# A change to a kernel

A Trainium2 kernel in Tile. Each change is traced through the code before it is run; then its result is given, and at the end why.

## The inputs

From the reference program:

~~~python
D_MODEL = 1024
BATCH = 1
SEQ = 1024
DEPTH = 2
CONV_WIDTH_MIX = D_MODEL // 2
CONV_GROUPS = 8
CONV_K = 3
DIFF_HEADS = 4
DIFF_HEAD_DIM = 64
DIFF_WIDTH = DIFF_HEADS * 2 * DIFF_HEAD_DIM
IN_WIDTH = 3 * CONV_WIDTH_MIX + 3 * DIFF_WIDTH
SPLITS = [CONV_WIDTH_MIX, 2 * CONV_WIDTH_MIX, 3 * CONV_WIDTH_MIX,
          3 * CONV_WIDTH_MIX + DIFF_WIDTH, 3 * CONV_WIDTH_MIX + 2 * DIFF_WIDTH]
Q_BLOCK = 128
ROPE_THETA = 10000.0
SUBLN_EPS = 1e-5
RWKV_HEAD = 64
RWKV_HEADS = D_MODEL // RWKV_HEAD
LORA_DECAY = 64
LORA_AAA = 64
LORA_MV = 32
LORA_GATE = 160
GN_EPS = 64e-5
D_FF = 2816
FFN_CONV_K = 3
DN_ALPHA = (2 * DEPTH) ** 0.25
DN_BETA = (8 * DEPTH) ** -0.25
LN_EPS = 1e-5
N_EVEN = (DEPTH + 1) // 2
N_ODD = DEPTH // 2
kernel_name = 'hybrid_shortconv_diffattn_rwkv7_deepnorm'
~~~

The reference program's inputs, by name, type and shape:

~~~text
x: float32 [1, 1024, 1024]
ev_w_in: float32 [1, 1024, 3072]
ev_conv_w: float32 [1, 3, 512]
ev_lam_q1: float32 [1, 64]
ev_lam_k1: float32 [1, 64]
ev_lam_q2: float32 [1, 64]
ev_lam_k2: float32 [1, 64]
ev_subln_g: float32 [1, 128]
ev_w_out: float32 [1, 1024, 1024]
rw_mix: float32 [1, 6, 1024]
rw_w_r: float32 [1, 1024, 1024]
rw_w_k: float32 [1, 1024, 1024]
rw_w_v: float32 [1, 1024, 1024]
rw_w_o: float32 [1, 1024, 1024]
rw_w0: float32 [1, 1024]
rw_w1: float32 [1, 1024, 64]
rw_w2: float32 [1, 64, 1024]
rw_a0: float32 [1, 1024]
rw_a1: float32 [1, 1024, 64]
rw_a2: float32 [1, 64, 1024]
rw_g1: float32 [1, 1024, 160]
rw_g2: float32 [1, 160, 1024]
rw_k_k: float32 [1, 1024]
rw_k_a: float32 [1, 1024]
rw_r_k: float32 [1, 16, 64]
rw_gn_g: float32 [1, 1024]
rw_gn_b: float32 [1, 1024]
rw_v0: float32 [0, 1024]
rw_v1: float32 [0, 1024, 32]
rw_v2: float32 [0, 32, 1024]
ffn_w_up: float32 [2, 1024, 5632]
ffn_conv_w: float32 [2, 3, 5632]
ffn_conv_b: float32 [2, 5632]
ffn_w_down: float32 [2, 2816, 1024]
ln1_g: float32 [2, 1024]
ln1_b: float32 [2, 1024]
ln2_g: float32 [2, 1024]
ln2_b: float32 [2, 1024]
~~~

## The kernel

This version passes the check below. Parts that the changes do not touch are left out, as marked.

~~~python
import itertools
import math
from contextlib import ExitStack
import numpy as np
import concourse.bass as bass
import concourse.tile as tile
from concourse import mybir
from concourse._compat import with_exitstack
F32 = mybir.dt.float32
F32R = mybir.dt.float32r
AF = mybir.ActivationFunctionType
ALU = mybir.AluOpType
AX = mybir.AxisListType
P = 128
T = 1024
D = 1024
KT = D // P
FF = 2816
NC = FF // P
ALPHA = 4.0 ** 0.25
LN_EPS = 1e-5
GN_EPS = 64e-5
SUB_EPS = 1e-5
LAM_INIT = 0.8 - 0.6 * math.exp(-0.0)
DECAY_C = math.exp(-0.5)
NEG = -1.0e30
AHEAD = 1500
LEAD = 2
FILL0 = (1, 1, 1, 1, 2, 2, 2, 2)
LOADS = (2, 0, 0, 6)
OPS = (1, 2, 2, 2, 0, 2, 2, 3)
FILL2 = (1, 1, 1, 1, 2, 2, 2, 2)
FILL3 = (3, 2, 1, 0, 0, 0, 0, 0)
_cols = {}
_n = 0
for _name, _w in (
    ("conv", 12), ("subg", 1),
    ("f0w", 132), ("f0b", 44), ("f1w", 132), ("f1b", 44),
    ("mix", 48), ("w0", 8), ("a0", 8), ("kk", 8), ("ka", 8), ("rk", 8), ("gng", 8), ("gnb", 8),
    ("l0g", 8), ("l0b", 8), ("l1g", 8), ("l1b", 8), ("l2g", 8), ("l2b", 8),
):
    _cols[_name] = (_n, _w)
    _n += _w
NPAR = _n
class Kern:
    def __init__(self, ctx, tc, ins, out):
        self.ctx, self.tc, self.nc = ctx, tc, tc.nc
        self.ins, self.out = ins, out
        nc = self.nc
        self.uid = 0
        self.pu = ctx.enter_context(tc.tile_pool(name="pu", bufs=40))
        self.pw = ctx.enter_context(tc.tile_pool(name="pw", bufs=6))
        self.pr = ctx.enter_context(tc.tile_pool(name="pr", bufs=2))
        self.ph = ctx.enter_context(tc.tile_pool(name="ph", bufs=2))
        self.ps = ctx.enter_context(tc.tile_pool(name="ps", bufs=4))
        self.pc = ctx.enter_context(tc.tile_pool(name="pc", bufs=1))
        self.pA = ctx.enter_context(tc.tile_pool(name="pA", bufs=2, space=bass.MemoryType.PSUM))
        self.pB = ctx.enter_context(tc.tile_pool(name="pB", bufs=4, space=bass.MemoryType.PSUM))
        self.pd = ctx.enter_context(tc.tile_pool(name="pd", bufs=1, space=bass.MemoryType.DRAM))
        self.par = self.pc.tile([P, NPAR], F32, name="par")
        self.ident = self.pc.tile([P, P], F32, name="ident")
        self.mhalf = self.pc.tile([P, 16], F32, name="mhalf")
        nc.vector.memset(self.mhalf, -0.5)
    def nm(self, s):
        self.uid += 1
        return f"{s}_{self.uid}"
    def U(self, s="u", dt=F32, shape=(P, 1024)):
        return self.pu.tile(list(shape), dt, tag="u", name=self.nm(s))
    def W(self, s="w", dt=F32R):
        return self.pw.tile([P, 1024], dt, tag="w", name=self.nm(s))
    def RAW(self, s="raw"):
        return self.pr.tile([P, 1024], F32, tag="raw", name=self.nm(s))
    def H(self, s="h"):
        return self.ph.tile([P, 512], F32, tag="h", name=self.nm(s))
    def S(self, w, s="s", tag=None, bufs=None):
        kw = {"bufs": bufs} if bufs else {}
        return self.ps.tile([P, w], F32, tag=tag or f"s{w}", name=self.nm(s), **kw)
    def A(self, s="psA"):
        return self.pA.tile([P, 1024], F32, tag="A", name=self.nm(s))
    def B(self, s="psB"):
        return self.pB.tile([P, 512], F32, tag="B", name=self.nm(s))
    def pc_(self, name, i=0):
        o, w = _cols[name]
        return self.par[:, o + i:o + i + 1]
    def split(self, raw, hi, lo):
        self.nc.scalar.copy(hi, raw)
        self.nc.vector.tensor_sub(lo, raw, hi.bitcast(F32))
    def load_split(self, src, alloc, s="w"):
        raw = self.RAW()
        self.nc.sync.dma_start(raw, src)
        hi, lo = alloc(s + "h", F32R), alloc(s + "l", F32R)
        self.split(raw, hi, lo)
        return hi, lo
    def load_split2(self, src, alloc, s="w", eng=None):
        raw = self.U(s + "r")
        self.nc.sync.dma_start(raw, src)
        hi, lo = alloc(s + "h", F32R), alloc(s + "l", F32R)
        if eng is None:
            self.nc.scalar.copy(hi, raw)
        else:
            eng.tensor_copy(hi, raw)
        self.nc.vector.tensor_sub(lo, raw, hi.bitcast(F32))
        return hi, lo
    def mm3(self, ps, ah, al, bh, bl, first, last):
        nc = self.nc
        nc.tensor.matmul(ps, ah, bh, start=first, stop=False)
        nc.tensor.matmul(ps, ah, bl, start=False, stop=False)
        nc.tensor.matmul(ps, al, bh, start=False, stop=last)
    def split_half(self, src, s="x"):
        t = self.U(s, F32R)
        self.nc.scalar.copy(t[:, :512], src)
        self.nc.vector.tensor_sub(t[:, 512:], src, t[:, :512].bitcast(F32))
        return t
    def col_tile(self, ps, wh, wl, xs, h):
        for kt in range(KT):
            ks = slice(kt * P, kt * P + P)
            x = xs[h][kt]
            self.mm3(ps, wh[:, ks], wl[:, ks], x[:, :512], x[:, 512:], kt == 0, kt == KT - 1)
    def ln_stats(self, r):
        nc = self.nc
        st = self.S(12, "bst")
        for j in range(2):
            nc.vector.bn_stats(st[:, j * 6:j * 6 + 6], r[:, j * 512:j * 512 + 512])
        mv = self.S(2, "mv")
        nc.vector.bn_aggr(mv, st)
        rs = self.S(1, "rstd")
        nc.gpsimd.tensor_scalar(rs, mv[:, 1:2], 1.0, LN_EPS, ALU.mult, ALU.add)
        nc.gpsimd.tensor_tensor(rs, rs, self.mhalf[:, 0:1], op=ALU.pow)
        return mv, rs
    def ln_norm(self, r):
        mv, rs = self.ln_stats(r)
        self.nc.vector.tensor_scalar(r, r, mv[:, 0:1], rs, ALU.subtract, ALU.mult)
        return r
    def bc_row(self, src_row, scale=None):
        t = self.U("bc")
        self.nc.sync.dma_start(t, src_row.broadcast_to([P, D]))
        if scale is not None:
            self.nc.gpsimd.tensor_scalar(t, t, scale, 0.0, ALU.mult, ALU.add)
        return t
    def ln_affine(self, dst, z, gbc, bbc, eng):
        eng.tensor_tensor(dst, z, gbc, op=ALU.mult)
        eng.tensor_tensor(dst, dst, bbc, op=ALU.add)
    def to_channels(self, zs, half, gname, bname, xs=None, xf=None):
        nc = self.nc
        hs = slice(half * 512, half * 512 + 512)
        for kt in range(KT):
            ps = self.B("tp")
            for j in range(4):
                nc.tensor.transpose(ps[:, j * P:j * P + P], zs[j][:, kt * P:kt * P + P], self.ident)
            dst = xf[kt][:, hs] if xf is not None else self.H("xfull")
            nc.scalar.activation(dst, ps, AF.Identity, bias=self.pc_(bname, kt), scale=self.pc_(gname, kt))
            if xs is not None:
                x = self.U("x", F32R)
# ... lines 154 to 156 left out
    def ffn(self, l, xs, acc, tail):
# ... lines 158 to 161 left out
        for gi, grp in enumerate(groups):
            gt, wd = [], []
            for c in grp:
                wd.append(self.load_split(wdn[l, c], self.U, "wd"))
                cv = []
                for part in range(2):
# ... lines 168 to 172 left out
                    cc = self.U("cv")
                    nc.scalar.activation(cc, ps, AF.Identity, bias=self.pc_(bname, ct), scale=self.pc_(wname, 88 + ct))
                    nc.vector.scalar_tensor_tensor(cc[:, 1:], ps[:, :T - 1], self.pc_(wname, 44 + ct), cc[:, 1:], ALU.mult, ALU.add)
                    nc.vector.scalar_tensor_tensor(cc[:, 2:], ps[:, :T - 2], self.pc_(wname, ct), cc[:, 2:], ALU.mult, ALU.add)
                    if part == 0:
                        nc.scalar.activation(cc, cc, AF.Silu)
# ... lines 179 to 195 left out
    def make_tail(self, gi, bi, row, mode):
        nc = self.nc
        res = {"acc": [], "z": []}
        def tail(t, r):
            if t == 0:
                res["g"], res["b"] = (self.bc_row(x, None if mode == "out" else ALPHA) for x in row)
            z = self.ln_norm(r)
            if mode == "out":
                o = self.U("o")
                self.ln_affine(o, z, res["g"], res["b"], nc.vector if t >= 5 else nc.gpsimd)
                nc.sync.dma_start(self.out[t * P:t * P + P, :], o)
                return
            if t == 0:
                if mode == "hl":
                    res["xs"] = [[], []]
                else:
                    res["xf"] = [self.U("xf") for _ in range(KT)]
            res["z"].append(z)
            an = self.U("acc")
            self.ln_affine(an, z, res["g"], res["b"], nc.gpsimd)
            if mode == "f32":
                nc.sync.dma_start(res["spill"][t], an)
            else:
                res["acc"].append(an)
            if t % 4 == 3:
# ... lines 221 to 223 left out
    def out_proj(self, w, yhl, resid, tail, in_w=(0, 1, 7), eng=None):
        nc = self.nc
        ws = []
        for kt in range(KT):
            ws.append(self.load_split2(w[kt], self.W if kt in in_w else self.U, "wo", eng))
            yield
        for t in range(8):
# ... lines 231 to 243 left out
    def mixer0(self, then):
        nc, ins = self.nc, self.ins
        win = ins["win"]
        load_w = lambda ct: self.load_split(win[ct], self.W, "wi")
        first = [self.load_split2(win[12 + 4 * which], self.W, "wi") for which in range(2)]
        xs = [[], []]
        for kt in range(KT):
# ... lines 251 to 254 left out
            if kt == 0:
                nc.sync.dma_start(self.par, ins["par"])
                nc.sync.dma_start(self.ident, ins["ident"])
        cosT = self.U("cos")
        sinT = self.U("sin")
        mneg = self.pc.tile([P, P], F32, tag="sq", name="mneg")
        ones = self.pc.tile([P, 1], F32, name="ones")
# ... lines 262 to 265 left out
        subg = self.pc.tile([P, 1], F32, name="subg")
        nc.gpsimd.tensor_scalar(subg, self.pc_("subg"), 1.0 - LAM_INIT, 0.0, ALU.mult, ALU.add)
        lam = self.pc.tile([P, 4], F32, name="lam")
        def make_lam():
            lamt = self.H("lam")
            lamv = lamt[:, 0:256].rearrange("p (a b) -> p a b", b=64)
            nc.sync.dma_start(lamv, ins["lam"].broadcast_to([P, 4, 64]))
            lp = lamt[:, 256:384].rearrange("p (a b) -> p a b", b=64)
            nc.vector.tensor_mul(lp[:, 0, :], lamv[:, 0, :], lamv[:, 1, :])
            nc.vector.tensor_mul(lp[:, 1, :], lamv[:, 2, :], lamv[:, 3, :])
            nc.vector.tensor_reduce(lam[:, 0:2], lp, axis=AX.X, op=ALU.add)
            nc.scalar.activation(lam[:, 0:2], lam[:, 0:2], AF.Exp)
            nc.vector.tensor_sub(lam[:, 2:3], lam[:, 0:1], lam[:, 1:2])
            nc.vector.tensor_scalar(lam[:, 3:4], lam[:, 2:3], 1.0, LAM_INIT, ALU.mult, ALU.add)
        qk, vt = {}, {}
        yb = [None] * 4
        yS = [self.pd.tile([P, T], F32, name=f"yS{i}") for i in range(KT - 1)]
        def proj_half(w, h):
            ps = self.B("pj")
            self.col_tile(ps, w[0], w[1], xs, h)
            return ps
        def evac_qk(f, ps, h, which):
            nc.scalar.activation(f[:, h * 512:h * 512 + 512], ps, AF.Copy, scale=0.125 if which == 0 else 1.0)
        def rope(hd, which, f):
            rot = self.U("qr")
            for b in range(2):
                nc.sync.dma_start(rot[b * 64:b * 64 + 32, :], f[b * 64 + 32:b * 64 + 64, :])
                nc.sync.dma_start(rot[b * 64 + 32:b * 64 + 64, :], f[b * 64:b * 64 + 32, :])
            nc.vector.tensor_mul(f, f, cosT)
            nc.vector.tensor_mul(rot, rot, sinT)
            nc.vector.tensor_add(f, f, rot)
            hi, lo = self.U("qh", F32R), self.U("ql", F32R)
            self.split(f, hi, lo)
            qk[hd, which] = (hi, lo)
        def qk_unit(hd, which):
            w = load_w(12 + which * 4 + hd)
            f = self.U("qf")
            for h in range(2):
                evac_qk(f, proj_half(w, h), h, which)
                if h == 1:
                    rope(hd, which, f)
                yield
        def v_unit(hd):
# ... lines 309 to 313 left out
            for h in range(2):
# ... lines 315 to 317 left out
                for j in range(4):
                    t = h * 4 + j
                    nc.tensor.transpose(ps[:, j * P:j * P + P], f[:, t * P:t * P + P], self.ident)
                hi, lo = vt[hd]
                nc.scalar.copy(hi[:, hs], ps)
# ... lines 323 to 347 left out
        def scores(hd, i):
            L = (i + 1) * P
# ... lines 350 to 401 left out
        def norm_stats(hd, ts):
            sq = self.U("sq")
            v = slice(ts[0] * P, ts[-1] * P + P)
            nc.scalar.activation(sq[:, v], yb[hd][:, v], AF.Square)
            ps = self.B("ss")
            for t in ts:
                nc.tensor.matmul(ps[:, t:t + 1], sq[:, t * P:t * P + P], ones, start=True, stop=True)
            rs = self.S(8, "rs")
            v = slice(ts[0], ts[-1] + 1)
            nc.vector.tensor_scalar(rs[:, v], ps[:, v], 1.0 / P, SUB_EPS, ALU.mult, ALU.add)
            nc.gpsimd.tensor_tensor(rs[:, v], rs[:, v], self.mhalf[:, v], op=ALU.pow)
            return rs
        def norm_apply(hd, ts, rs):
            n = len(ts)
            for h in range(0, n, 4):
                m = min(4, n - h)
                ps = self.B("rb")
                for j in range(m):
                    t = ts[h + j]
                    nc.tensor.transpose(ps[:, j * P:j * P + P], rs[:, t:t + 1].broadcast_to([P, P]), self.ident)
                v = yb[hd][:, ts[h] * P:(ts[h] + m) * P]
                nc.vector.scalar_tensor_tensor(v, v, subg, ps[:, :m * P], ALU.mult, ALU.mult)
        ys = [{}, {}]
        y3 = []
        def operands(h):
            for kt in (0, 1, 2, 4, 5, 6, 3):
                f = self.RAW("yf")
                nc.sync.dma_start(f[:, :512], yS[kt][:, h * 512:h * 512 + 512])
                ys[h][kt] = self.split_half(f[:, :512], "y")
                yield
        def operand3(ts):
            if not y3:
                y3.extend(self.U("y3", F32R) for _ in range(2))
            v = slice(ts[0] * P, ts[-1] * P + P)
            self.split(yb[3][:, v], y3[0][:, v], y3[1][:, v])
        def get(kt, t):
            if kt == KT - 1:
                return tuple(y[:, t * P:t * P + P] for y in y3)
            y, o = ys[t // 4][kt], (t % 4) * P
            return y[:, o:o + P], y[:, 512 + o:512 + o + P]
        def drain(gen, n=1000):
            for _ in range(n):
                if next(gen, self) is self:
                    return
        def seq(*gens):
            for g in gens:
                yield from g
# ... lines 449 to 451 left out
        pss = [[self.B("pj") for _ in range(2)] for _ in range(2)]
        for kt in range(KT):
            ks = slice(kt * P, kt * P + P)
            for h in range(2):
                x = xs[h][kt]
                for which in range(2):
                    wh, wl = first[which]
                    self.mm3(pss[which][h], wh[:, ks], wl[:, ks], x[:, :512], x[:, 512:], kt == 0, kt == KT - 1)
        for which in range(2):
            for h in range(2):
                evac_qk(fs[which], pss[which][h], h, which)
        for which in range(2):
            drain(unit, 1)
# ... lines 465 to 467 left out
        after = then(get)
# ... lines 469 to 472 left out
        def follow(hd, i, p):
# ... lines 474 to 477 left out
            values(hd, qp)
            ts = [2 * qp, 2 * qp + 1] if hd == 3 else list(range(8)) if qp == 3 else None
            if ts:
                rs = norm_stats(hd, ts)
                def apply():
                    norm_apply(hd, ts, rs)
                    if hd == 3:
                        operand3(ts)
                    else:
                        nc.sync.dma_start(yS[4 + hd], yb[hd])
                late.append(apply)
        plan = [FILL0] * 2 + [FILL2, FILL3]
        for hd in range(4):
            for i in range(8):
# ... lines 492 to 499 left out
                if hd == 3:
                    drain(after, LOADS[i] if i < 4 else 4)
                    drain(ops, OPS[i])
        follow(*prev)
# ... lines 504 to 507 left out
    def rwkv(self, xf, then):
# ... lines 509 to 512 left out
        der = pc.tile([P, 80], F32, name="der")
        nc.vector.tensor_scalar(der[:, 0:48], par[:, mixo:mixo + 48], -1.0, 1.0, ALU.mult, ALU.add)
        for i, n in enumerate(("w0", "a0", "ka")):
            o = _cols[n][0]
            nc.vector.tensor_scalar(der[:, 48 + 8 * i:56 + 8 * i], par[:, o:o + 8], 0.5, 0.0, ALU.mult, ALU.add)
        nc.vector.tensor_scalar(der[:, 72:80], der[:, 64:72], -1.0, 1.0, ALU.mult, ALU.add)
        onem = lambda i: der[:, i:i + 1]
        hw0, ha0, hka, omk = (lambda c: der[:, 48 + c:49 + c]), (lambda c: der[:, 56 + c:57 + c]), (lambda c: der[:, 64 + c:65 + c]), (lambda c: der[:, 72 + c:73 + c])
        ind = pc.tile([P, 2], F32, name="ind")
        nc.sync.dma_start(ind, ins["ind"])
        blk = pc.tile([P, P], F32, tag="sq", name="blk")
        nc.sync.dma_start(blk, ins["blk"])
        msk = pc.tile([P, P], F32, name="msk")
        nc.sync.dma_start(msk, ins["msk"])
        gc = pc.tile([P, 2, 2, 2, 16], F32, name="gc")
        gateS = [pd.tile([4, P, T], F32, name=f"gateS{i}") for i in range(2)]
        rTS = [pd.tile([P, T], F32, name=f"rTS{i}") for i in range(8)]
        boS = [pd.tile([P, T], F32, name=f"boS{i}") for i in range(8)]
        xfS = [pd.tile([P, T], F32, name=f"xfS{i}") for i in range(8)]
        for kt in range(KT):
            nc.sync.dma_start(xfS[kt], xf[kt])
        bvS = [pd.tile([4, P, T], F32, name=f"bvS{i}") for i in range(2)]
        vS = [pd.tile([8, P, 512], F32, name=f"vS{i}") for i in range(2)]
        aS, rS = ([pd.tile([4, P, T], F32, name=f"{n}S{i}") for i in range(2)] for n in "ar")
        bkS = [pd.tile([4, P, 2 * T], F32, name=f"bkS{i}") for i in range(2)]
        def variant(i, kt, x=None, h=None, eng=None):
            xm = self.U("xm")
            x = xf[kt] if x is None else x
            o, n = (0, T) if h is None else (h * 512, 512)
            nc.scalar.activation(xm[:, :n], x[:, o:o + n], AF.Identity, scale=onem(i * 8 + kt))
            f = 0 if o else 1
            (eng or nc.vector).scalar_tensor_tensor(xm[:, f:n], x[:, o + f - 1:o + n - 1], self.pc_("mix", i * 8 + kt), xm[:, f:n], ALU.mult, ALU.add)
            return xm
        def ahead(items, make, n=2):
            made = []
            for j in range(len(items) + n):
                if j < len(items):
                    made.append(make(items[j]))
                if j >= n:
                    yield items[j - n], made[j - n]
        def split2(src):
            t = self.U("xv", F32R)
            nc.vector.tensor_copy(t[:, :512], src)
            nc.vector.tensor_sub(t[:, 512:], src, t[:, :512].bitcast(F32))
            return t
        def spread(xs, i, src=None):
            def make(kt):
                x = None
                if src is not None:
                    x = self.U("xf")
                    nc.sync.dma_start(x, src[kt])
                return variant(i, kt, x)
            for kt, xm in ahead(range(KT), make):
                for h in range(2):
                    xs[h].append(split2(xm[:, h * 512:h * 512 + 512]))
                yield
        def lora1(steps):
            lws, pss = {}, {}
            for i, js in steps:
                for j in js:
                    lws[j] = self.W("lw", F32)
                    nc.sync.dma_start(lws[j], ins["lo1"][j])
                    pss[j] = [self.B("lo") for _ in range(2)]
            yield
            for kt, xms in ahead(range(KT), lambda kt: [variant(i, kt) for i, _ in steps]):
                for (i, js), xm in zip(steps, xms):
                    for j in js:
                        for h in range(2):
                            nc.tensor.matmul(pss[j][h], lws[j][:, kt * P:kt * P + P], xm[:, h * 512:h * 512 + 512], start=kt == 0, stop=kt == KT - 1)
                yield
            return pss
        hid = self.U("hidlo", F32R)
        whi, ahi = self.U("whi", F32R), self.U("ahi", F32R)
        gfS = [pd.tile([P, T], F32, name=f"gfS{i}") for i in range(2)]
        def loras():
            pss = yield from lora1([(5, (2, 3))])
            for j in (2, 3):
                g = self.U("gf")
                for h in range(2):
                    nc.scalar.activation(g[:, h * 512:h * 512 + 512], pss[j][h], AF.Tanh, scale=0.5)
                nc.vector.tensor_scalar(g, g, 0.5, 0.5, ALU.mult, ALU.add)
                nc.sync.dma_start(gfS[j - 2], g)
            yield
            pss = yield from lora1([(1, (0,)), (4, (1,))])
            th = self.U("th")
            for h in range(2):
                hs = slice(h * 512, h * 512 + 512)
                nc.scalar.activation(th[:, hs], pss[0][h], AF.Tanh)
                nc.scalar.copy(ahi[:, hs], pss[1][h])
                nc.vector.tensor_sub(hid[64:128, hs], pss[1][h][64:128, :], ahi[64:128, hs].bitcast(F32))
            nc.vector.tensor_copy(whi, th)
            nc.vector.tensor_sub(hid[0:64, :], th[0:64, :], whi[0:64, :].bitcast(F32))
        def load_w(w, ct):
            return self.load_split(w[ct], self.W, "wp")
        def project(xs, w, evac, by_half=False, ws=None, pair=True):
            ws = ws or [load_w(w, ct) for ct in range(2)]
            def step(ps, w, kt, h):
                ks = slice(kt * P, kt * P + P)
                x = xs[h][kt]
                self.mm3(ps[:, h * 512:h * 512 + 512], w[0][:, ks], w[1][:, ks], x[:, :512], x[:, 512:], kt == 0, kt == KT - 1)
            pss = [self.A("pr") for _ in range(2)]
            steps = [(kt, h) for kt in range(KT) for h in range(2)]
            if by_half:
                steps = [(kt, h) for h in range(2) for kt in range(KT)]
            for n, (kt, h) in enumerate(steps):
                for wt, ps in zip(ws, pss):
                    step(ps, wt, kt, h)
                if n in (5, 11):
                    yield n // 6, "m"
            nxt = load_w(w, 2)
            for ct in range(2):
                evac(ct, pss[ct])
                yield ct, "e"
            for ct in range(2, 6 if pair else 8):
                wt = nxt
                ps = self.A("pr")
# ... lines 629 to 637 left out
            if pair:
                ws = [nxt, load_w(w, 7)]
                pss = [self.A("pr") for _ in range(2)]
                for n in range(KT + LEAD):
                    for ps, wt, kt in zip(pss, ws, (n, n - LEAD)):
                        if 0 <= kt < KT:
                            for h in range(2):
                                step(ps, wt, kt, h)
                    if n == KT - 1:
                        evac(6, pss[0])
                    yield n, "t"
                evac(7, pss[1])
                yield 7, "e"
        def drain(gen, n=1000):
            for _ in range(n):
                try:
                    next(gen)
                except StopIteration as e:
                    return e.value
        def r_evac(ct, ps):
            f = self.U("rT")
            nc.scalar.copy(f, ps)
            nc.sync.dma_start(rTS[ct], f)
        xs = [[], []]
        for h in range(2):
            for kt, xm in ahead(range(KT), lambda kt: variant(0, kt, h=h)):
                xs[h].append(split2(xm[:, :512]))
        lo = loras()
        xk = [[], []]
        kops = spread(xk, 2)
        wks = []
        for ct, at in project(xs, ins["wr"], r_evac, True):
            if at != "t":
                drain(lo, 2)
# ... lines 672 to 679 left out
        def gates():
# ... lines 681 to 694 left out
            for ct in range(8):
                cs = slice(ct * P, ct * P + P)
                ps = self.A("gt")
                for h in range(2):
                    hs = slice(h * 512, h * 512 + 512)
                    nc.tensor.matmul(ps[:, hs], w2a[0][:, cs], gah[:, hs], start=True, stop=False)
                    nc.tensor.matmul(ps[:, hs], w2a[0][:, cs], gal[:, hs], start=False, stop=False)
                    nc.tensor.matmul(ps[:, hs], w2a[1][:, cs], gah[:, hs], start=False, stop=False)
                    nc.tensor.matmul(ps[:, hs], w2b[0:96, cs], gst[0:96, hs], start=False, stop=True)
                g = self.U("gate")
                nc.scalar.copy(g, ps)
                nc.sync.dma_start(gateS[ct // 4][ct % 4], g)
                yield
        def lora2_w(j, lo_first):
            raw = self.RAW()
            nc.sync.dma_start(raw, ins["lo2"][j])
            st, tmp = self.U("l2s", F32R), self.U("l2t", F32R)
            hi, lo = (slice(64, 128), slice(0, 64)) if lo_first else (slice(0, 64), slice(64, 128))
            nc.scalar.copy(tmp, raw)
            nc.scalar.copy(st[hi, :], raw[hi, :])
            nc.vector.tensor_sub(st[lo, :], raw[lo, :], tmp[lo, :].bitcast(F32))
            return st
        w2s = lora2_w(0, False)
        a2s = lora2_w(1, True)
        cmask = self.U("cmask")
        nc.sync.dma_start(cmask, ins["cmask"].broadcast_to([P, T]))
        xv, wvs, parts = [[], []], [], {}
        ch = lambda ap: ap.rearrange("p (c s) -> p c s", s=64)
        ch2 = lambda ap: ap.rearrange("p (c a s) -> p c a s", a=2, s=64)
        half = lambda h: slice(h * 64, h * 64 + 64)
        def lora2(st, rows, hi, cs):
            pss = []
            for h in range(2):
                hs = slice(h * 512, h * 512 + 512)
                ps = self.B("l2")
                nc.tensor.matmul(ps, st[:, cs], hi[:, hs], start=True, stop=False)
                nc.tensor.matmul(ps, st[rows, cs], hid[rows, hs], start=False, stop=True)
                pss.append(ps)
            return pss
        def k_evac(ct, psk):
            cs = slice(ct * P, ct * P + P)
            kp = self.U("kp")
            psa = lora2(a2s, slice(64, 128), ahi, cs)
            ta = self.U("ta")
            for h in range(2):
                nc.scalar.activation(ta[:, h * 512:h * 512 + 512], psa[h], AF.Tanh, scale=0.5, bias=ha0(ct))
            nc.scalar.activation(kp, ta, AF.Identity, scale=hka(ct), bias=omk(ct))
            psw = lora2(w2s, slice(0, 64), whi, cs)
            e1 = self.U("e1")
            for h in range(2):
                nc.scalar.activation(e1[:, h * 512:h * 512 + 512], psw[h], AF.Tanh, scale=0.5, bias=hw0(ct))
            nc.gpsimd.tensor_scalar(e1, e1, 0.5, 0.5, ALU.mult, ALU.add)
            yield
            psk = psk[0]
            kk, sq, e2 = self.U("kk"), self.U("sq"), self.U("e2")
            nc.scalar.activation(kk, psk, AF.Identity, scale=self.pc_("kk", ct))
            nc.vector.tensor_mul(kp, kp, psk)
            nc.scalar.activation(sq, kk, AF.Square)
            nc.vector.tensor_tensor_scan(e2, cmask, e1, 0.0, ALU.mult, ALU.add)
            nc.scalar.activation(e1, e2, AF.Exp, scale=-DECAY_C)
            nc.scalar.activation(e2, e2, AF.Exp, scale=DECAY_C)
            for hd in range(2):
                nc.scalar.copy(gc[half(ct % 4 // 2), ct // 4, ct % 2, hd, :], ch(e1)[hd * 64:hd * 64 + 64, :, 63])
            yield
            pss = self.B("ss")
            for t in range(8):
                nc.tensor.matmul(pss[:, 2 * t:2 * t + 2], sq[:, t * P:t * P + P], ind, start=True, stop=True)
            rs = self.S(16, "krs")
            nc.vector.tensor_scalar(rs, pss[:, :16], 1e-24, None, ALU.max)
            nc.gpsimd.tensor_tensor(rs, rs, self.mhalf, op=ALU.pow)
            nc.gpsimd.tensor_scalar(sq.rearrange("p (h o) -> p h o", o=64), rs.rearrange("p (h o) -> p h o", o=1).broadcast_to([P, 16, 64]), 1.0, 0.0, ALU.mult, ALU.add)
            yield
            for h in range(2):
                pt = self.B("kb")
                for j in range(4):
                    t = h * 4 + j
                    nc.tensor.transpose(pt[:, j * P:j * P + P], sq[:, t * P:t * P + P], self.ident)
                hs = slice(h * 512, h * 512 + 512)
                nc.vector.tensor_mul(kk[:, hs], kk[:, hs], pt)
            rT = self.U("rT")
            nc.sync.dma_start(rT, rTS[ct])
            g, j = ct // 4, ct % 4
            nc.vector.scalar_tensor_tensor(ta, ta, 1.0, kk, ALU.add, ALU.mult)
            for h in range(2):
                bk = self.U("bk")
                hs = slice(h * 512, h * 512 + 512)
                bv_ = ch2(bk)
                fb = j // 2
                nc.vector.scalar_tensor_tensor(bv_[:, :, fb, :], ch(ta[:, hs]), 0.5, ch(e2[:, hs]), ALU.mult, ALU.mult)
                nc.gpsimd.tensor_tensor(bv_[:, :, 1 - fb, :], ch(kp[:, hs]), ch(e2[:, hs]), op=ALU.mult)
                nc.sync.dma_start(bkS[g][j, :, h * 1024:h * 1024 + 1024], bk)
            nc.vector.scalar_tensor_tensor(ch(kk)[:, :, 1:], ch(kk)[:, :, 1:], -1.0, ch(e1)[:, :, :63], ALU.mult, ALU.mult)
            nc.vector.tensor_scalar(ch(kk)[:, :, 0], ch(kk)[:, :, 0], -1.0, None, ALU.mult)
            nc.sync.dma_start(aS[g][j], kk)
            nc.vector.scalar_tensor_tensor(kp, kp, self.pc_("rk", ct), rT, ALU.mult, ALU.mult)
            nc.sync.dma_start(boS[ct], kp)
            nc.gpsimd.tensor_tensor(rT, rT, e1, op=ALU.mult)
            nc.sync.dma_start(rS[g][j], rT)
        def k_pre(ct):
            psk = []
            parts[ct] = (psk, k_evac(ct, psk))
            drain(parts[ct][1], 1)
        def k_step(ct, psk):
            parts[ct][0].append(psk)
            drain(parts[ct][1], 1)
            if ct and ct != 6:
                drain(parts[ct - 1][1])
        vops = spread(xv, 3, xfS)
        for ct, at in project(xk, ins["wk"], k_step, ws=wks):
            if at == "m":
                k_pre(ct)
                if ct > 1:
                    drain(parts[ct - 1][1], 1)
            if at == "t":
                if ct == 0:
                    drain(parts[5][1], 1)
                if ct == 2:
                    drain(parts[5][1])
                if ct in (3, 5):
                    k_pre((ct + 9) // 2)
                if ct >= LEAD:
                    drain(vops, 1)
                if ct in (1, KT - 2):
                    wvs.append(load_w(ins["wv"], len(wvs)))
        bvs = {}
        def load_bv(ct):
            bvs[ct] = self.U("bv")
            nc.sync.dma_start(bvs[ct], boS[ct])
        def v_evac(ct, ps):
            if ct == 0:
                load_bv(0)
            f = self.U("vT")
            nc.scalar.copy(f, ps)
            bv = bvs[ct]
            if ct < 7:
                load_bv(ct + 1)
            o = self.U("vtok")
            for h in range(2):
                hs = slice(h * 512, h * 512 + 512)
                pt = self.B("vt")
                for j in range(4):
                    nc.tensor.transpose(pt[:, j * P:j * P + P], f[:, (h * 4 + j) * P:(h * 4 + j + 1) * P], self.ident)
                nc.scalar.copy(o[:, hs], pt)
            nc.sync.dma_start(vS[ct // 4][:, :, ct % 4 * P:ct % 4 * P + P].rearrange("t p c -> p t c"), o.rearrange("p (t c) -> p t c", c=P))
            for h in range(2):
                hs = slice(h * 512, h * 512 + 512)
                pt = self.B("bo")
                nc.tensor.matmul(pt, blk, bv[:, hs], start=True, stop=True)
                nc.vector.tensor_mul(bv[:, hs], f[:, hs], pt)
            nc.sync.dma_start(bvS[ct // 4][ct % 4], bv)
        ST = pc.tile([P, 2, 256], F32, name="ST")
        nc.gpsimd.memset(ST, 0.0)
        YS = [[pd.tile([P, 1024], F32, name=f"YS{q}_{i}") for i in range(2)] for q in range(4)]
        mbc = [msk[:, j * 64:j * 64 + 64].rearrange("p (o b t) -> p o b t", o=1, b=1).broadcast_to([P, 2, 4, 64]) for j in range(2)]
        Z = [self.W("z", F32) for _ in range(2)]
        for z in Z:
            nc.gpsimd.memset(z, 0.0)
        turn = [0]
        def chunk_operands(q, g, s, a):
            bk, z = self.W("bk", F32), Z[turn[0]]
            turn[0] = 1 - turn[0]
            nc.sync.dma_start(bk.rearrange("p (i c) -> p i c", i=2), bkS[g][2 * s:2 * s + 2, :, q * 512:q * 512 + 512].rearrange("i p c -> p i c"))
            zv = z.rearrange("p (i h c) -> p i h c", i=2, h=2)
            for hd in range(2):
                nc.sync.dma_start(zv[half(hd), :, hd, :], (aS, rS)[a][g][2 * s:2 * s + 2, half(hd), q * 256:q * 256 + 256].rearrange("i p c -> p i c"))
            return bk, z.rearrange("p (i h c t) -> p i h c t", i=2, h=2, t=64)
        def chunk_products(bk, zv, i):
            ps = self.B("am")
            for c in range(4):
                nc.tensor.matmul(ps[:, c * P:c * P + P].rearrange("p (h t) -> p h t", h=2), bk[:, i * 512 + c * P:i * 512 + c * P + P], zv[:, i, :, c, :], start=True, stop=True)
            return ps.rearrange("p (c h t) -> p h c t", c=4, h=2)
        def prepare1(q, g, u):
            XS = []
            tD = pd.tile([2, 32, 32, 32], F32, name=self.nm("tD"))
# ... lines 869 to 881 left out
            G = self.U("G")
# ... lines 883 to 886 left out
            R = self.W("R", F32)
# ... lines 888 to 891 left out
            for r in range(1, 31):
                nj, nt = (r + 1) // 2, 31 - r
                tv = R[:, 512:512 + nj * nt].rearrange("p (j t) -> p j t", t=nt)
                nc.vector.tensor_tensor(tv, Rv[:, :nj, r:r + 1].broadcast_to([P, nj, nt]),
                                        Gv[:, r:r + 1, r + 1:].broadcast_to([P, nj, nt]), op=ALU.mult)
                nc.vector.tensor_add(Rv[:, :nj, r + 1:], Rv[:, :nj, r + 1:], tv)
                if r in (8, 16):
# ... lines 899 to 902 left out
            tT = pd.tile([2, 32, 16, 2, 32], F32, name=self.nm("tT"))
            tU = pd.tile([32, 32, 32], F32, name=self.nm("tU"))
# ... lines 905 to 909 left out
        def prepare3(q, g, u):
            AR, BKT = [], []
            for s in range(2):
                ar, bt = self.U("ar"), self.U("bkt")
                bk, zv = chunk_operands(q, g, s, 1)
                for i in range(2):
                    pv = chunk_products(bk, zv, i)
                    ad = ar[:, i * 512:i * 512 + 512].rearrange("p (h c t) -> p h c t", h=2, t=64)
                    nc.scalar.copy(ad, pv)
                    nc.gpsimd.tensor_tensor(ad, ad, mbc[1], op=ALU.mult)
                    pt = self.B("bt")
                    for c in range(4):
                        nc.tensor.transpose(pt[:, c * P:c * P + P], bk[:, i * 512 + c * P:i * 512 + c * P + P], self.ident)
                    nc.scalar.copy(bt[:, i * 512:i * 512 + 512], pt)
                    yield
                AR.append(ar)
                BKT.append(bt)
            u["AR"], u["BKT"] = AR, BKT
        def prepare2(q, g, u):
            XS, tT, tU = u["XS"], u["tT"], u["tU"]
            TT = self.U("TT")
            tv = TT.rearrange("p (h t) -> p h t", t=64)
            for s in range(2):
                nc.gpsimd.memset(tv[64 * s + 32:64 * s + 64, :, 0:32], 0.0)
                for b in range(2):
                    nc.sync.dma_start(tv[64 * s + 32 * b:64 * s + 32 * b + 32, :, b * 32:b * 32 + 32],
# ... lines 936 to 939 left out
            yield
            pt = self.B("mg")
            pm = self.H("pm")
            lo = [slice(64 * s, 64 * s + 32) for s in range(2)]
            hi = [slice(64 * s + 32, 64 * s + 64) for s in range(2)]
            for h in range(16):
                for s in range(2):
                    a = XS[s][:, h * 64:h * 64 + 64]
                    nc.tensor.matmul(pt[hi[s], h * 32:h * 32 + 32], a[lo[s], 32:64], a[lo[s], 0:32], start=True, stop=True)
            for s in range(2):
                nc.vector.tensor_copy(pm[hi[s], :].rearrange("p (h j a) -> p h j a", a=2, j=16), pt[hi[s], :512].rearrange("p (h a j) -> p h j a", a=2, j=16))
            yield
            pt = self.B("mg")
            for h in range(16):
                for s in range(2):
                    nc.tensor.matmul(pt[lo[s], h * 32:h * 32 + 32], pm[hi[s], h * 32:h * 32 + 32], TT[hi[s], h * 64 + 32:h * 64 + 64], start=True, stop=True)
            for s in range(2):
                nc.scalar.copy(tv[lo[s], :, 32:64], pt[lo[s], :].rearrange("p (h t) -> p h t", t=32))
            yield
            XV = []
            RB = self.U("rb")
            for s in range(2):
                pairs = lambda S: S[g][2 * s:2 * s + 2, :, q * 256:q * 256 + 256].rearrange("i (h p) t -> p (i h) t", h=2)
                nc.sync.dma_start(XS[s][half(s), :].rearrange("p (n t) -> p n t", n=4), pairs(aS))
                xv = self.U("xv")
                nc.sync.dma_start(xv[half(1 - s), :].rearrange("p (c v) -> p c v", c=4),
                                  vS[g][2 * q:2 * q + 2, :, s * 256:s * 256 + 256].rearrange("t (a s) v -> s (t a) v", a=2))
                nc.sync.dma_start(RB[half(s), :].rearrange("p (n t) -> p n t", n=4), pairs(rS))
                XV.append(xv)
            u["XV"], u["RB"] = XV, RB
            yield
        hot = lambda: self.tc.high_priority(AHEAD)
        heads = [(n, s, half(s), ((n // 2) * 8 + (n % 2) * 4) * 64, (n // 2) * 512 + (n % 2) * 64) for n in range(4) for s in range(2)]
        def chunks(work, pump):
            ps_ = self.A("sq")
            po_ = self.B("po")
            at = []
# ... lines 977 to 983 left out
            xss = []
            with hot():
                for q, g, u, c, ps, po in at:
                    for n, s, F, o, _ in heads:
                        nc.tensor.matmul(ps[F, n * 64:n * 64 + 64], u["XS"][s][:, o + c * 64:o + c * 64 + 64], u["XV"][s][:, c * 256 + n * 64:c * 256 + n * 64 + 64], start=True, stop=True)
                    xs = self.S(256, "xs")
                    nc.scalar.copy(xs, ps[:, 0:256])
                    xss.append(xs)
            for w, (q, g, u, c, ps, po) in enumerate(at):
                for n, s, F, _, _ in heads:
                    nc.tensor.matmul(po[F, n * 64:n * 64 + 64], u["RB"][F, n * 256 + c * 64:n * 256 + c * 64 + 64], u["XV"][s][F, c * 256 + n * 64:c * 256 + n * 64 + 64], start=w == 0 and n == 0, stop=False)
            pump()
            with hot():
                for (q, g, u, c, ps, po), xs in zip(at, xss):
                    for n, s, F, o, _ in heads:
                        nc.tensor.matmul(ps[F, 256 + n * 64:320 + n * 64], u["TT"][F, o + c * 64:o + c * 64 + 64], xs[F, n * 64:n * 64 + 64], start=True, stop=True)
                    for s in range(2):
                        nc.scalar.copy(u["XV"][s][half(s), c * 256:c * 256 + 256], ps[half(s), 256:512])
            pump()
            with hot():
                for q, g, u, c, ps, po in at:
                    if q == 3 and c == 3:
                        continue
                    for n, s, F, _, o in heads:
                        nc.tensor.matmul(ps[F, n * 64:n * 64 + 64], u["BKT"][s][:, o + c * P:o + c * P + 64], u["XV"][s][:, c * 256 + n * 64:c * 256 + n * 64 + 64], start=True, stop=True)
                    sm = self.S(256, "sm")
                    nc.vector.tensor_add(sm, ps[:, 0:256], ST[:, g, :])
                    gv = lambda F: gc[F, g, :, :, 4 * q + c:4 * q + c + 1].rearrange("p a h o -> p (a h) o").broadcast_to([F.stop - F.start, 4, 64])
                    v4 = lambda ap: ap.rearrange("p (n v) -> p n v", v=64)
                    if c < 3:
                        for s in range(2):
                            F = half(s)
                            nc.vector.tensor_tensor(v4(u["XV"][s][F, c * 256 + 256:c * 256 + 512]), v4(sm[F, :]), gv(F), op=ALU.mult)
                    eng = nc.gpsimd if c < 3 else nc.vector
                    eng.tensor_tensor(v4(ST[:, g, :]), v4(sm), gv(slice(0, P)), op=ALU.mult)
            pump()
            for w, (q, g, u, c, ps, po) in enumerate(at):
                for n, s, F, o, _ in heads:
                    nc.tensor.matmul(po[F, n * 64:n * 64 + 64], u["AR"][s][:, o + c * 64:o + c * 64 + 64], u["XV"][s][:, c * 256 + n * 64:c * 256 + n * 64 + 64], start=False, stop=w == len(at) - 1 and n == 3)
            for q, g, u, c, ps, po in at:
                nc.scalar.copy(u["O"][:, c * 256:c * 256 + 256], po)
            pump()
        def finish(q, g, O):
            Ov = O.rearrange("p (h v) -> p h v", v=64)
            mu = self.S(16, "gmu")
            nc.vector.tensor_reduce(mu, Ov, axis=AX.X, op=ALU.add)
            nc.vector.tensor_scalar(mu, mu, 1.0 / 64, None, ALU.mult)
            bc = lambda t: t.rearrange("p (h o) -> p h o", o=1).broadcast_to([P, 16, 64])
            nc.vector.tensor_tensor(Ov, Ov, bc(mu), op=ALU.subtract)
            yield
            Y = self.W("Y", F32)
            nc.scalar.activation(Y, O, AF.Square)
            vr = self.S(16, "gvr")
            nc.vector.tensor_reduce(vr, Y.rearrange("p (h v) -> p h v", v=64), axis=AX.X, op=ALU.add)
            nc.vector.tensor_scalar(vr, vr, 1.0 / 64, GN_EPS, ALU.mult, ALU.add)
            nc.gpsimd.tensor_tensor(vr, vr, self.mhalf, op=ALU.pow)
            nc.vector.tensor_tensor(Ov, Ov, bc(vr), op=ALU.mult)
            bv, gt = self.RAW("bv"), self.RAW("gt")
            for t, src in ((bv, bvS), (gt, gateS)):
                nc.gpsimd.dma_start(t.rearrange("p (i t) -> p i t", i=4), src[g][:, :, q * 256:q * 256 + 256].rearrange("i p t -> p i t"))
            yield
            for i in range(2):
                pt = self.B("yt")
                for c in range(4):
                    nc.tensor.transpose(pt[:, c * P:c * P + P], O[:, c * 256 + i * P:c * 256 + i * P + P], self.ident)
                for s in range(2):
                    pr = 2 * s + i
                    kt = 4 * g + pr
                    nc.scalar.activation(Y[:, pr * 256:pr * 256 + 256].rearrange("p (c t) -> p c t", t=64), pt.rearrange("p (c s t) -> p c s t", s=2, t=64)[:, :, s, :],
                                         AF.Identity, scale=self.pc_("gng", kt), bias=self.pc_("gnb", kt))
                yield
            eng = nc.vector if q == 3 else nc.gpsimd
            eng.tensor_tensor(Y, Y, bv, op=ALU.add)
            eng.tensor_tensor(Y, Y, gt, op=ALU.mult)
            nc.gpsimd.dma_start(YS[q][g], Y)
            yield
        units = [(q, g) for q in range(4) for g in range(2)]
        n_u = len(units)
        U_ = [{} for _ in range(n_u)]
        none = iter(())
        p1, p2, p3 = ((lambda i, f=f: f(*units[i], U_[i]) if i < n_u else none) for f in (prepare1, prepare2, prepare3))
        def chain(*gens):
            for gen in gens:
                yield from gen
# ... lines 1068 to 1071 left out
        for ct, at in vgen:
# ... lines 1073 to 1080 left out
        def take(q, g):
            if (q, g) not in hl:
                hl[q, g] = self.load_split2(YS[q][g], self.U, "yh")
            return hl[q, g]
        def get(kt, t):
            h, l = take(t // 2, kt // 4)
            o = (kt % 4) * 256 + (t % 2) * P
            return h[:, o:o + P], l[:, o:o + P]
        after = then(get)
# ... lines 1090 to 1124 left out
def build(tc, ins, out, stop=None):
    with ExitStack() as ctx:
        k = Kern(ctx, tc, ins, out)
        nc = k.nc
        def res_tail(alpha, tail):
            def f(t, r, dh, ps):
                ds_ = slice(dh * 512, dh * 512 + 512)
                nc.vector.scalar_tensor_tensor(r[:, ds_], r[:, ds_], alpha, ps, ALU.mult, ALU.add)
                if dh == 1:
                    tail(t, r)
            return f
        r0 = {}
        x = ins["x"]
        def first_out(get):
            tail, res = k.make_tail("l0g", "l0b", (ins["lng"][0:1, :], ins["lnb"][0:1, :]), "hl")
            yield from k.out_proj(ins["wout"], get, [x[t * P:t * P + P, :] for t in range(8)], res_tail(ALPHA, tail))
            r0.update(res)
# ... lines 1142 to 1151 left out
        r1["spill"] = [k.pd.tile([P, D], F32, name=f"resS{t}") for t in range(8)]
        k.ffn(0, r0["xs"], r0["acc"], tail)
        r2 = {}
        def mix_out(get):
            tail, res = k.make_tail("l2g", "l2b", (ins["lng"][2:3, :], ins["lnb"][2:3, :]), "hl")
            yield from k.out_proj(ins["wo"], get, r1["spill"], res_tail(1.0, tail), in_w=(3, 4), eng=nc.vector)
            r2.update(res)
# ... lines 1159 to 1171 left out
    def cols(w):
        n = w.shape[1] // P
        return np.ascontiguousarray(w.reshape(KT, P, n, P).transpose(2, 1, 0, 3)).reshape(n, P, KT * P)
# ... lines 1175 to 1181 left out
    def lo1(w, reps):
        w = np.concatenate([w] * reps, axis=1)
        w = np.concatenate([w, w[:, :P - w.shape[1]]], axis=1) if w.shape[1] < P else w
        return np.ascontiguousarray(w.reshape(KT, P, P).transpose(1, 0, 2)).reshape(P, KT * P)
# ... lines 1186 to 1190 left out
    def put(name, a):
        a = np.asarray(a).reshape(-1, P).T
        c, w = _cols[name]
        assert a.shape[1] == w, (name, a.shape)
        par[:, c:c + w] = a
# ... lines 1196 to 1227 left out
def kernel(**inputs):
    import concourse.bacc as bacc
    from concourse.bass_utils import run_bass_kernel_spmd
    arrays = pack(inputs)
    nc = bacc.Bacc("TRN2", target_bir_lowering=False, num_devices=1)
    ins = {n: nc.dram_tensor(n, a.shape, mybir.dt.from_np(a.dtype), kind="ExternalInput").ap() for n, a in arrays.items()}
    out = nc.dram_tensor("out", (T, D), F32, kind="ExternalOutput").ap()
    with tile.TileContext(nc, schedule_with_timeline_sim=True) as tc:
        build(tc, ins, out)
    r = run_bass_kernel_spmd(nc, [arrays], core_ids=[0])
    return r.results[0]["out"].reshape(1, T, D)
~~~

## The check

Each version is built for the chip and then run in the instruction-level simulator with its race detector on. The run must end, and the outputs must be finite and agree with the reference within bounds. A version can fail by a data race, a semaphore race, a deadlock, NaN or inf, wrong values, a read of memory that it has not written, or a refusal by the build. The simulator fills memory that was never written with NaN and refuses most reads of bytes that still belong to an earlier tile. Tile gives a tile its slot at its first write; tiles of one tag take their slots in the order in which the code first writes them, while other ready work may be reordered; a deadlock over slots is found when the kernel is built.

## Change 1, to the kernel above

~~~diff
--- before.py
+++ after.py
@@ -26,6 +26,9 @@
 NEG = -1.0e30
 AHEAD = 1500
 LEAD = 2
+NH = 100
+E1D = 1
+RTD = 1
 FILL0 = (1, 1, 1, 1, 2, 2, 2, 2)
 LOADS = (2, 0, 0, 6)
 OPS = (1, 2, 2, 2, 0, 2, 2, 3)
@@ -743,9 +746,12 @@
             e1 = self.U("e1")
             for h in range(2):
                 nc.scalar.activation(e1[:, h * 512:h * 512 + 512], psw[h], AF.Tanh, scale=0.5, bias=hw0(ct))
-            nc.gpsimd.tensor_scalar(e1, e1, 0.5, 0.5, ALU.mult, ALU.add)
+            (nc.vector if E1D else nc.gpsimd).tensor_scalar(e1, e1, 0.5, 0.5, ALU.mult, ALU.add)
             yield
             psk = psk[0]
+            g, j = ct // 4, ct % 4
+            rT = self.U("rT")
+            nc.sync.dma_start(rT, rTS[ct])
             kk, sq, e2 = self.U("kk"), self.U("sq"), self.U("e2")
             nc.scalar.activation(kk, psk, AF.Identity, scale=self.pc_("kk", ct))
             nc.vector.tensor_mul(kp, kp, psk)
@@ -755,25 +761,30 @@
             nc.scalar.activation(e2, e2, AF.Exp, scale=DECAY_C)
             for hd in range(2):
                 nc.scalar.copy(gc[half(ct % 4 // 2), ct // 4, ct % 2, hd, :], ch(e1)[hd * 64:hd * 64 + 64, :, 63])
-            yield
-            pss = self.B("ss")
-            for t in range(8):
-                nc.tensor.matmul(pss[:, 2 * t:2 * t + 2], sq[:, t * P:t * P + P], ind, start=True, stop=True)
-            rs = self.S(16, "krs")
-            nc.vector.tensor_scalar(rs, pss[:, :16], 1e-24, None, ALU.max)
-            nc.gpsimd.tensor_tensor(rs, rs, self.mhalf, op=ALU.pow)
-            nc.gpsimd.tensor_scalar(sq.rearrange("p (h o) -> p h o", o=64), rs.rearrange("p (h o) -> p h o", o=1).broadcast_to([P, 16, 64]), 1.0, 0.0, ALU.mult, ALU.add)
-            yield
-            for h in range(2):
-                pt = self.B("kb")
-                for j in range(4):
-                    t = h * 4 + j
-                    nc.tensor.transpose(pt[:, j * P:j * P + P], sq[:, t * P:t * P + P], self.ident)
-                hs = slice(h * 512, h * 512 + 512)
-                nc.vector.tensor_mul(kk[:, hs], kk[:, hs], pt)
-            rT = self.U("rT")
-            nc.sync.dma_start(rT, rTS[ct])
-            g, j = ct // 4, ct % 4
+            bo = self.U("bo")
+            nc.vector.scalar_tensor_tensor(bo, kp, self.pc_("rk", ct), rT, ALU.mult, ALU.mult)
+            nc.sync.dma_start(boS[ct], bo)
+            (nc.vector if RTD else nc.gpsimd).tensor_tensor(rT, rT, e1, op=ALU.mult)
+            nc.sync.dma_start(rS[g][j], rT)
+            yield
+            pri = lambda: self.tc.high_priority(NH) if NH else ExitStack()
+            with pri():
+                pss = self.B("ss")
+                for t in range(8):
+                    nc.tensor.matmul(pss[:, 2 * t:2 * t + 2], sq[:, t * P:t * P + P], ind, start=True, stop=True)
+                rs = self.S(16, "krs")
+                nc.vector.tensor_scalar(rs, pss[:, :16], 1e-24, None, ALU.max)
+                nc.gpsimd.tensor_tensor(rs, rs, self.mhalf, op=ALU.pow)
+                nc.gpsimd.tensor_scalar(sq.rearrange("p (h o) -> p h o", o=64), rs.rearrange("p (h o) -> p h o", o=1).broadcast_to([P, 16, 64]), 1.0, 0.0, ALU.mult, ALU.add)
+            yield
+            with pri():
+                for h in range(2):
+                    pt = self.B("kb")
+                    for j in range(4):
+                        t = h * 4 + j
+                        nc.tensor.transpose(pt[:, j * P:j * P + P], sq[:, t * P:t * P + P], self.ident)
+                    hs = slice(h * 512, h * 512 + 512)
+                    nc.vector.tensor_mul(kk[:, hs], kk[:, hs], pt)
             nc.vector.scalar_tensor_tensor(ta, ta, 1.0, kk, ALU.add, ALU.mult)
             for h in range(2):
                 bk = self.U("bk")
@@ -786,10 +797,6 @@
             nc.vector.scalar_tensor_tensor(ch(kk)[:, :, 1:], ch(kk)[:, :, 1:], -1.0, ch(e1)[:, :, :63], ALU.mult, ALU.mult)
             nc.vector.tensor_scalar(ch(kk)[:, :, 0], ch(kk)[:, :, 0], -1.0, None, ALU.mult)
             nc.sync.dma_start(aS[g][j], kk)
-            nc.vector.scalar_tensor_tensor(kp, kp, self.pc_("rk", ct), rT, ALU.mult, ALU.mult)
-            nc.sync.dma_start(boS[ct], kp)
-            nc.gpsimd.tensor_tensor(rT, rT, e1, op=ALU.mult)
-            nc.sync.dma_start(rS[g][j], rT)
         def k_pre(ct):
             psk = []
             parts[ct] = (psk, k_evac(ct, psk))
~~~

### Trace

**Step 1. The hunks in order.**
- Constants `NH = 100`, `E1D = 1`, `RTD = 1`; no memory.
- `e1` affine: moves from `nc.gpsimd` to `nc.vector`; SBUF tile of tag "u", [128,1024].
- After the first yield: `g, j = ct // 4, ct % 4`, `rT = self.U("rT")` and its load from `rTS[ct]` now stand before `kk, sq, e2`.
- After the `gc` copies: new `bo` of tag "u", stored to `boS[ct]`; `rT` times `e1` moves to `nc.vector` and is stored to `rS[g][j]`, ahead of the second yield.
- The "ss" and "kb" blocks (pool tag "B") are wrapped in `with pri():`; the old `rT` load and the old `g, j` line after them go.
- The tail loses its four lines for `boS` and `rS`. The `bkS` and `aS` stores stay.

**Step 2. Engine moves.** Is `tensor_scalar` on `e1` legal on the Vector engine? One SBUF input, SBUF output, two immediates: legal. `rT * e1` has two SBUF inputs, both starting at partition 0, so both in the same quadrant. `bo` reads `kp`, `rT` and a pointer scalar from `par`, all starting at partition 0. The hang rule of the Trainium skill's Vector page needs two SBUF tensor inputs that start in different quadrants; none here does. Closed.

**Step 3. `rT` and `rTS`.** Is `rTS[ct]` written before the earlier load? `r_evac` does `nc.sync.dma_start(rTS[ct], f)` within `project(xs, ins["wr"], r_evac, True)`, a loop that stands before `project(xk, ins["wk"], k_step, ws=wks)`. The read remains later in the trace, and Tile draws the dependency from the tile's access history. Closed.

**Step 4. Values of `bo` and `rS`.** At the new place `kp` already holds `kp * psk` from `nc.vector.tensor_mul(kp, kp, psk)`. The old code formed `kp * rk * rT` from the same contents, after the `bk` reads. The new code writes a separate tile, so `ch(kp[:, hs])` still finds the unmultiplied value for `bv_`. `rT * e1` follows `nc.scalar.activation(e1, e2, AF.Exp, scale=-DECAY_C)`, so `e1` is the decay, as before; `bo` reads `rT` ahead of its overwrite. The index in `rS[g][j]` is used right after the assignment: ct = 0 gives [0][0], ct = 5 gives [1][1], ct = 7 gives [1][3]. Is `j` rebound between? The lines between hold loops `for hd in range(2)` only. So `rS` is filled in all eight places, and `boS[ct]` likewise.

**Step 5. The priority blocks.** Does a `with pri()` stay open across a yield? The first closes before the yield, the second opens after it and closes before `nc.vector.scalar_tensor_tensor(ta, ...)`. Another generator's instructions do not fall inside. The PSUM tiles are still "ss" once and "kb" twice, in the same order of first writes. Closed.

**Step 6. Slots of tag "u".** One more tile, `bo`, per ct, and `rT` starts earlier. In the second section the tiles held are kp, ta, e1, rT, kk, sq, e2, bo: eight; `rT` and `bo` end with their stores, which wait on nothing later in the code. In the old last section kp, ta, e1, kk, e2, rT and two `bk` stood together; the new one has no `rT` there. No cycle shows in the printed lines. The `project` lines are partly left out, so an exact count is not formed.

**Step 7. The name `j`.** `k_evac` is one function, so `j` is one local across all its yields. After `g, j = ct // 4, ct % 4` the code reaches, after the third yield,

`for j in range(4):`
`    t = h * 4 + j`

inside `for h in range(2)`. When that ends, `j` is 3 whatever `ct` is. Formerly the assignment stood after this loop and restored `j`. Does any line restore it now? The diff leaves no other `g, j =` line between the loop and the tail. So what does the tail use?
- `fb = j // 2` is 3 // 2 = 1 for every ct; it should be 0 for ct % 4 of 0 or 1.
- `nc.sync.dma_start(bkS[g][j, :, h * 1024:h * 1024 + 1024], bk)` goes to row 3 always.
- `nc.sync.dma_start(aS[g][j], kk)` goes to row 3 always.

By hand: ct = 0: g = 0, j starts 0, rS[0][0], then loop, j = 3, stores go to bkS[0][3] and aS[0][3]. ct = 1: again bkS[0][3], aS[0][3]. ct = 4: g = 1, rows [1][3]. ct = 7: [1][3], the only group-1 store in its proper place. `g` is untouched, so it stays right.

**Step 8. Who writes rows 0, 1, 2?** `aS` and `bkS` are DRAM tiles of [4, P, T] and [4, P, 2*T], made in `rwkv`. The only printed stores to them are the two of step 7. Could a left-out line fill them? Nothing printed suggests a second writer, and the passing code fills each row by these same stores. Rows 0, 1 and 2 of both groups are thus never written. The four stores to row 3 of a group overlap, but Tile tracks write after write, so they are ordered and not a race.

**Step 9. Who reads them?** `chunk_operands` loads `bkS[g][2 * s:2 * s + 2, ...]`: s = 0 reads rows 0 and 1, both unwritten; s = 1 reads rows 2 and 3. With a = 0 it loads `aS` alike. `prepare3` calls it with a = 1, so there z comes from `rS`, which is sound, but `bk` comes from the unwritten rows. `chunk_products` then multiplies: `nc.tensor.matmul(ps..., bk..., zv...)`. `prepare2` also loads `pairs(aS)` into `XS[s]`, and `chunks` uses that in its first matmul.

Is the failure a refusal, or a value? Each `pd` tile has its own name and one buffer, so no earlier tile is seen to own those bytes; the reads lie inside a tile that was partly written, with in-range indices. The simulator holds NaN in such bytes. If the DMA copied NaN to SBUF, the matmuls would give NaN; the masking by `mbc[1]` is a multiply, which keeps NaN. The state `ST` and `u["O"]` would follow, then the group norm and the output.

**Step 10. Weighing.** Engine moves, early `rT`, `bo` and priorities close. The rebinding of `j` is certain on every schedule, since it is decided while Python traces the kernel. The build has no reason in the printed lines to refuse. Wrong values from `fb` and row 3 come too, but unwritten rows are met with the first units (q = 0, g = 0, s = 0). The forecast is NaN on the way through the chunk products, with a flagged read of never-written memory as the near alternative name for the same fault.

Verdict before the run: it produces NaN or inf (chance of passing: 2 in 100).

### Result

The version produced NaN or inf.

~~~text
NonfiniteError: aS0_8685 has 32768 nan elements, 100%
~~~

## Trying a fix

Step 7 found this fault. The message's aS0 is the DRAM tile aS[0], and its 32768 nan elements match one load of two rows by 64 partitions by 256 columns: rows 0 and 1, never stored because the transpose loop leaves j at 3. The loop needs its own index name.

~~~diff
--- before.py
+++ after.py
@@ -781,7 +781,7 @@
                 for h in range(2):
                     pt = self.B("kb")
-                    for j in range(4):
-                        t = h * 4 + j
-                        nc.tensor.transpose(pt[:, j * P:j * P + P], sq[:, t * P:t * P + P], self.ident)
+                    for b in range(4):
+                        t = h * 4 + b
+                        nc.tensor.transpose(pt[:, b * P:b * P + P], sq[:, t * P:t * P + P], self.ident)
                     hs = slice(h * 512, h * 512 + 512)
                     nc.vector.tensor_mul(kk[:, hs], kk[:, hs], pt)
~~~

With the transposes counted by b, j keeps ct % 4 through the tail, so fb and the rows of bkS and aS are right for all eight ct, and every row is written. The transposes themselves are unchanged. No tile or instruction is added by the patch. The remaining risk is the change's own extra tile bo and earlier rT under tag "u" with 40 slots; its deadlock would have shown at the build, which the failing version already passed. Chance of passing: 93 in 100.

The patched version passed the check.

The run confirms that a separate loop index is enough: the priority blocks with `NH = 100`, the Vector moves, the early `rT` and the extra `bo` all stayed and passed together, though no run tested any of them alone. The patch cures the fault, adds no ordering and gives up nothing of the change. That one load of rows 0 and 1 was the read at fault is likely only, since the `chunk_operands` call with a = 0 is in left-out lines. The patched version was not run on a chip.

## Why change 1 failed

Code rule: in one Python function a `for` target rebinds the local of that name, also across the yields of a generator. Change 1 moved `g, j = ct // 4, ct % 4` ahead of `for j in range(4):` in the "kb" block. In the passing kernel the assignment stood after that loop, and so protected the tail. A chip would be harmed too: it would read whatever DRAM held in the rows that were not stored.

The trace in hindsight. Step 7 decided it, and steps 8 and 9 carried it to the unwritten rows. One clause is false: step 10's "Wrong values from `fb` and row 3 come too". Row 3 of each group ends with the stores of ct = 3 and, likely, of ct = 7, whose last drain is in left-out lines; for both, `j` = 3 and `fb` = 1 are right, and the earlier contents are overwritten before they are read. Step 10's "on the way through the chunk products" is settled more sharply: the message names a tile of `aS` itself, so the NaN was reported at a read of `aS` rather than at a product. Step 8's absence of a second writer rested on printed lines only, and the 100% bears it out for the part that was read.

To carry over. When a change moves an assignment earlier in a Python kernel function, check every loop between its new place and its last use for a target of the same name, and recompute the indices used after that loop.
